# A change to a kernel

A Trainium2 kernel in raw Bass. Each change is traced through the code before it is run; then its result is given, and at the end why.

## The inputs

From the reference program:

~~~python
D_MODEL = 2048
BATCH = 1
SEQ = 256
DEPTH = 1
MEM_LEN = 256
HEAD_DIM = 64
RWKV_WIDTH = D_MODEL // 2
RWKV_HEADS = RWKV_WIDTH // HEAD_DIM
DECAY_LORA = max(32, int(round(1.8 * RWKV_WIDTH ** 0.5 / 32)) * 32)
AAA_LORA = max(32, int(round(1.8 * RWKV_WIDTH ** 0.5 / 32)) * 32)
GATE_LORA = max(32, int(round(0.6 * RWKV_WIDTH ** 0.8 / 32)) * 32)
GN_EPS = 64e-5
SWA_WIDTH = D_MODEL - RWKV_WIDTH
SWA_Q_HEADS = SWA_WIDTH // HEAD_DIM
SWA_KV_HEADS = max(1, SWA_Q_HEADS // 8)
SWA_GROUP = SWA_Q_HEADS // SWA_KV_HEADS
WINDOW = 128
BLOCK = 128
ROPE_THETA = 10000.0
SHIFT_COLS = 3 * RWKV_WIDTH + DECAY_LORA + AAA_LORA + GATE_LORA
SWA_COLS = SWA_WIDTH + 2 * SWA_KV_HEADS * HEAD_DIM
IN_COLS = SHIFT_COLS + SWA_COLS
XATTN_HEADS = 4
XATTN_HEAD_DIM = D_MODEL // XATTN_HEADS
D_FF = ((8 * D_MODEL // 3 + 255) // 256) * 256
RMS_EPS = 1e-6
NEG_INF = -1e30
kernel_name = 'hymba_rwkv7_swa_sink_macaron_layer'
~~~

The reference program's inputs, by name, type and shape:

~~~text
x: float32 [1, 256, 2048]
mem: float32 [1, 256, 2048]
f1_norm: float32 [1, 2048]
f1_gate: float32 [1, 2048, 5632]
f1_up: float32 [1, 2048, 5632]
f1_down: float32 [1, 5632, 2048]
mix_norm: float32 [1, 2048]
w_in: float32 [1, 2048, 4640]
b_in_attn: float32 [1, 1280]
rw_mu: float32 [1, 3360]
rw_w0: float32 [1, 1024]
rw_decay_up: float32 [1, 64, 1024]
rw_a0: float32 [1, 1024]
rw_aaa_up: float32 [1, 64, 1024]
rw_gate_up: float32 [1, 160, 1024]
rw_k_k: float32 [1, 1024]
rw_k_a: float32 [1, 1024]
rw_r_k: float32 [1, 16, 64]
rw_lnx_w: float32 [1, 1024]
rw_lnx_b: float32 [1, 1024]
attn_sinks: float32 [1, 16]
w_out: float32 [1, 2048, 2048]
b_out: float32 [1, 2048]
xa_norm: float32 [1, 2048]
mem_norm: float32 [1, 2048]
w_xq: float32 [1, 2048, 2048]
w_xkv: float32 [1, 2048, 4096]
w_xo: float32 [1, 2048, 2048]
f2_norm: float32 [1, 2048]
f2_gate: float32 [1, 2048, 5632]
f2_up: float32 [1, 2048, 5632]
f2_down: float32 [1, 5632, 2048]
final_norm: float32 [2048]
~~~

## The kernel

This version passes the check below. Parts that the changes do not touch are left out, as marked.

~~~python
from contextlib import ExitStack
import numpy as np
import concourse.bass as bass
from concourse import mybir
F32 = mybir.dt.float32
F32R = mybir.dt.float32r
ALU = mybir.AluOpType
ACT = mybir.ActivationFunctionType
AX_X = mybir.AxisListType.X
P = 128
D = 2048
T = 256
KT = D // P
# ... lines 14 to 18 left out
C = 1024
UN = C // P
# ... lines 21 to 25 left out
L = 64
# ... lines 27 to 29 left out
COLS = 2 * P
# ... lines 31 to 34 left out
STEPS = D_FF // COLS
# ... lines 36 to 105 left out
    def before(self, b, i=0, nb=0):
# ... lines 107 to 121 left out
def build(nc, A, out):
    W, B = Weights(), Blocks()
    full = [True] * 4
    V_UP1, B_UP1 = W.add(full, 2 * STEPS), B.add([0, 1], STEPS)
# ... lines 126 to 136 left out
    V_DOWN2, B_DOWN2 = W.add([True] * 11 + [False], 8), B.add([1, 0], 4)
    X1, MIX, MEM, XA, F2, FINAL = range(6)
    FILL_X, FILL_MIX, FILL_MEM, FILL_XA, FILL_F2 = range(5)
    ctx = ExitStack()
    with ctx:
# ... lines 142 to 144 left out
        def S(name):
            if name not in sems:
                sems[name] = ctx.enter_context(nc.semaphore(name))
            return sems[name]
        def need(eng, i, *names):
            for n in names:
                eng.wait_ge(S(n), i + 1)
# ... lines 152 to 160 left out
        sq = sb("sq", [P, 2, T])
        sqacc = sb("sqacc", [P, T])
        ones = sb("ones", [P, P])
        ident = sb("unit", [P, P])
        ms = sb("ms", [P, T])
        rstd = sb("rstd", [P, T])
        small = sb("small", [P, 152])
# ... lines 168 to 171 left out
        M = sb("M", [P, M_WORDS])
# ... lines 173 to 231 left out
        Yi = xview(1024, UN, P)
        gup = M[:, X0[0]:X0[0] + 2 * C].rearrange("p (a b) -> p a b", b=C)
# ... lines 234 to 238 left out
        Sc = view(512, UN, L)
# ... lines 240 to 244 left out
        KX = view(KT * T, KT, T)
        VX = view(2 * D, 2, D)
# ... lines 247 to 253 left out
        mid = ctx.enter_context(nc.psum_tensor("mid", [P, 4, 512], F32))
        bank = [mid[:, n, :] for n in range(4)]
        b8 = [bk.rearrange("p (u t) -> p u t", t=L) for bk in bank]
        b4 = [bk.rearrange("p (u t) -> p u t", t=P) for bk in bank]
        b2 = [bk.rearrange("p (u t) -> p u t", t=T) for bk in bank]
        two = [mid[:, 2 * n:2 * n + 2, :].rearrange("p b (u t) -> p (b u) t", t=P) for n in range(2)]
        dram_x = nc.dram_tensor("spill_x", (D, T), F32, kind="Internal").ap().rearrange("(t p) n -> p t n", p=P)
        dram_k = nc.dram_tensor("spill_k", (D, T), F32, kind="Internal").ap().rearrange("(t p) n -> p t n", p=P)
        dram_v = nc.dram_tensor("spill_v", (T, D), F32, kind="Internal").ap().rearrange("(t p) n -> p t n", p=P)
# ... lines 263 to 275 left out
        def pc(name, k=0):
            a = PCOL[name] + k
            return par[:, bass.ds(a, 1)] if not isinstance(a, int) else par[:, a:a + 1]
        def plain(eng):
            eng.sem_inc(S("passed"), 1)
        def per_unit(name):
            return par[:, PCOL[name]:PCOL[name] + UN].unsqueeze(2).to_broadcast([P, UN, L])
# ... lines 283 to 290 left out
        def load(sp, v, src, i=0, per=0):
            s, n = v % RING, W.uses(v, i, per)
            if W.count(v) > 1:
                sp.wait_ge(low_ready[s], n - 1)
                if not isinstance(i, int):
                    plain(sp)
            sp.dma_start(raw[:, s, :].rearrange("p (t n) -> p t n", n=src.shape[2]), src).then_inc(raw_landed[s], 16)
        def split_high(act, v, i=0, per=0):
            if W.missing(v):
                return
            s, n = v % RING, W.uses(v, i, per)
            act.wait_ge(raw_landed[s], 16 * n)
            if W.count(v) > 1:
                act.wait_ge(parts_used[s], n - 1)
            act.activation(parts[:, s, :, 0, :], raw[:, s, :].rearrange("p (t n) -> p t n", n=COLS), ACT.Copy)\
               .then_inc(high_ready[s], 1)
        def split_low(dve, v, i=0, per=0):
# ... lines 308 to 311 left out
            dve.tensor_tensor(parts[:, s, :, 1, :], raw[:, s, :].rearrange("p (t n) -> p t n", n=COLS),
                              parts[:, s, :, 0, :].bitcast(F32), ALU.subtract).then_inc(low_ready[s], 1)
        def ahead(split, eng, v, chunks, i=0, per=0):
            for j in range(chunks):
                split(eng, v + j + LEAD, i, per)
# ... lines 317 to 345 left out
        def copy_low(act, b, v_last, i=0, per=0):
            p = B.pair[b]
            act.wait_ge(parts_used[v_last % RING], W.uses(v_last, i, per))
            act.activation(low[:, p, :, :], acc[p][:, :, 1, :], ACT.Copy).then_inc(low_copied, 1)
        def add_low(dve, b, i=0, nb=0):
            p = B.pair[b]
            dve.wait_ge(low_copied, b + 1 + i * nb)
            dve.tensor_tensor(total[:, :, :], acc[p][:, :, 0, :], low[:, p, :, :], ALU.add).then_inc(bank_free[p], 1)
            dve.wait_ge(bank_free[p], 2 + B.before(b, i, nb))
        rb = rstd[:, :].unsqueeze(1).to_broadcast([P, 2, T])
        def fill_act(act, norm, gain, blk, src, fill):
            for e in range(2):
# ... lines 358 to 364 stand in the diff
            plain(act)
            act.activation(sq[:, :, :], src[:, bass.ds(2 * blk, 2), :], ACT.Square).then_inc(S("sq_ready"), 1)
        def fill_dve(dve, gain, blk, src, fill):
            dve.wait_ge(S("xs_high"), 8 * fill + blk + 1)
            for e in range(2):
                k = 2 * blk + e
                m = dve.scalar_tensor_tensor(xs[:, bass.ds(k, 1), 1, :], src[:, bass.ds(k, 1), :], pc(gain, k),
                                             xs[:, bass.ds(k, 1), 0, :].bitcast(F32), ALU.mult, ALU.subtract)
            m.then_inc(S("xs_ready"), 1)
        def filled(fill):
# ... lines 375 to 392 stand in the diff
                for e in range(2):
                    pe.matmul(to[:, 256 + e:257 + e], sqacc[:, e * P:(e + 1) * P], ones[:, 0:1],
                              start=True, stop=True)
            pe.matmul(to[:, 0:T], ones[:, :], sqacc[:, :], start=True, stop=True).then_inc(S("ms_ready"), 1)
        def norm_act(act, norm):
            act.wait_ge(S("ms_eps"), norm + 1)
            if norm == MEM:
                act.activation(small[:, 146:148], small[:, 144:146], ACT.Sqrt)
            act.activation(ms[:, :], ms[:, :], ACT.Sqrt).then_inc(S("root_ready"), 1)
        def norm_dve(dve, norm):
            dve.wait_ge(S("ms_ready"), norm + 1)
            to = bank[2 if norm == MEM else 0]
            if norm == MEM:
                dve.tensor_scalar(small[:, 144:146], to[:, 256:258], RMS_EPS, None, ALU.add)
            dve.tensor_scalar(ms[:, :], to[:, 0:T], RMS_EPS, None, ALU.add).then_inc(S("ms_eps"), 1)
            dve.wait_ge(S("root_ready"), norm + 1)
            if norm == MEM:
                dve.reciprocal(rcol[:, :], small[:, 146:148])
            dve.reciprocal(rstd[:, :], ms[:, :]).then_inc(S("dve_step"), 1)
# ... lines 412 to 415 left out
        def ffn_act(act, ffn, b0, v0, vend):
# ... lines 417 to 421 left out
            def up_part(b, v, step, i=0):
# ... lines 423 to 425 left out
                plain(act)
                act.activation(hs[:, bass.ds(step * 2, 2), 0, :], total[:, :, :], ACT.Copy)\
                   .then_inc(S("hidden_high"), 1)
            gate_part(b0, v0)
            with act.Fori(0, STEPS - 1) as i:
                ahead(split_high, act, v0 + 4, 4, i, 8)
                up_part(b0 + 1, v0 + 4, i, i)
                ahead(split_high, act, v0 + 8, 4, i, 8)
                gate_part(b0 + 2, v0 + 8, i)
            ahead(split_high, act, vend - 4, 4)
            up_part(b0 + 2 * STEPS - 1, vend - 4, STEPS - 1)
        def ffn_dve(dve, ffn, b0, v0, vend):
# ... lines 438 to 440 left out
            def up_part(b, step, i=0):
# ... lines 442 to 451 left out
                dve.tensor_tensor(hs[:, bass.ds(step * 2, 2), 1, :], total[:, :, :],
                                  hs[:, bass.ds(step * 2, 2), 0, :].bitcast(F32), ALU.subtract)\
                   .then_inc(S("hidden_split"), 1)
            gate_part(b0)
            with dve.Fori(0, STEPS - 1) as i:
                own.rounds(i, 2)
                ahead(split_low, dve, v0 + 4, 4, i, 8)
                up_part(b0 + 1, i, i)
                ahead(split_low, dve, v0 + 8, 4, i, 8)
                gate_part(b0 + 2, i)
            own.end(STEPS - 1)
            ahead(split_low, dve, vend - 4, 4)
            up_part(b0 + 2 * STEPS - 1, STEPS - 1)
        def ffn_pe(pe, ffn, b0, v0, vend, norm, fill):
            products(pe, b0, v0, 4, xs, filled(fill))
            norm_pe(pe, norm)
            with pe.Fori(0, STEPS - 1) as i:
# ... lines 469 to 475 left out
        def resid_act(act, res, b, v_last, blk, norm, gain, fill, i=0, per=0):
            copy_low(act, b, v_last, i, per)
            act.wait_ge(S("x_updated"), 8 * res + blk + 1)
            plain(act)
            if fill is None:
# ... lines 481 to 486 stand in the diff
            add_low(dve, b, i, nb)
            xx = x[:, bass.ds(2 * blk, 2), :]
            if bias:
                for e in range(2):
                    xe = x[:, bass.ds(2 * blk + e, 1), :]
                    m = dve.scalar_tensor_tensor(xe, total[:, e:e + 1, :], pc(bias, 2 * blk + e), xe, ALU.add, ALU.add)
            else:
                m = dve.scalar_tensor_tensor(xx, total[:, :, :], half, xx, ALU.mult, ALU.add)
            m.then_inc(S("x_updated"), 1)
            dve.wait_ge(S("x_updated"), 8 * res + blk + 1)
            if fill is not None:
                fill_dve(dve, gain, blk, x, fill)
        @block.sync
        def _(sp):
            def cols(name):
                return A[name].rearrange("(t p) n -> p t n", p=P)
            def piece(w, j, c0):
                return w[:, KC * j:KC * (j + 1), c0:c0 + COLS] if isinstance(c0, int) else \
                    w[:, KC * j:KC * (j + 1), bass.ds(c0, COLS)]
            def ffn(v_up, v_down, pre):
                wg, wu, wd = cols(pre + "_gate"), cols(pre + "_up"), cols(pre + "_down")
                for j in range(8):
                    load(sp, v_up + j, piece((wg, wu)[j // 4], j % 4, 0))
                with sp.Fori(0, STEPS - 1) as i:
                    for j in range(8):
                        load(sp, v_up + 8 + j, piece((wg, wu)[j // 4], j % 4, i * COLS + COLS), i, 8)
                with sp.Fori(0, 8) as i:
                    for j in range(11):
                        load(sp, v_down + j, piece(wd, j, i * COLS), i, 12)
            def square(v, name, c0=0, order=(0, 1, 2, 3)):
                w = cols(name)
                with sp.Fori(0, 8) as i:
                    for j in range(4):
                        load(sp, v + j, piece(w, order[j], i * COLS + c0), i, 4)
            ffn(V_UP1, V_DOWN1, "f1")
            win = cols("w_in")
            for b in range(4):
                for j in range(4):
# ... lines 525 to 531 stand in the diff
                load(sp, V_LORA + j, piece(win, j, LORA_COL))
            for j in range(2):
                load(sp, V_TAIL + j, win[:, 8 * j:8 * j + 8, TAIL_COL:TAIL_COL + P])
            with sp.Fori(0, 12) as i:
                for j in range(4):
                    load(sp, V_RKV + j, piece(win, j, i * COLS), i, 4)
            wkv = cols("w_xkv")
            for j in range(4):
                load(sp, V_MEM + j, piece(wkv, j, 0))
            with sp.Fori(0, TC - 1) as c:
                for m in range(1, 5):
                    for j in range(4):
                        load(sp, V_MEM + 4 * m + j, piece(wkv, j, mem_block(m, c)[1] * COLS), c, 16)
            for m in range(1, 4):
                for j in range(4):
                    load(sp, V_MEM + 4 * m + j, piece(wkv, j, mem_block(m, TC - 1)[1] * COLS), TC - 1, 16)
            square(V_OUT, "w_out", 0, (2, 3, 0, 1))
# ... lines 549 to 556 stand in the diff
        def _(pool):
            pool.memset(small[:, 140:141], 0.0).then_inc(bank_free[0], 1)
            pool.memset(small[:, 141:142], 0.0).then_inc(bank_free[1], 1)
            pool.memset(small[:, 142:143], 0.0).then_inc(S("sq_added"), 1)
            pool.memset(ones[:, :], 1.0 / D).then_inc(S("ones_ready"), 1)
            sum_squares(pool, X1)
            sum_squares(pool, MIX)
# ... lines 564 to 572 stand in the diff
            pool.dma_start(daw[0:64, :], A["rw_decay_up"]).then_inc(S("rw_tables"), 16)
            pool.dma_start(daw[64:128, :], A["rw_aaa_up"]).then_inc(S("rw_tables"), 16)
            pool.wait_ge(S("swa_done"), 4)
            pool.dma_start(dram_q, q_all).then_inc(S("y_spilled"), 16)
            for m in (Bh, Kh, Abd, AakT, Pm):
                pool.memset(m, 0.0).then_inc(S("rw_cleared"), 1)
            for p in range(2):
# ... lines 580 to 590 stand in the diff
                    .then_inc(S("X_pairs"), 1)
                need(pool, c, "X_pairs")
                pool.tensor_tensor(Xi, Xi, ident[:, :].unsqueeze(1).to_broadcast([P, UN, P]), ALU.add)
                for n in range(5):
                    if n:
                        pool.wait_ge(S("P_done"), c * 5 + n)
                    a = rwc["level"][0] + n * P
                    pool.tensor_tensor(Am, Araw, rwt[:, a:a + P].unsqueeze(1).to_broadcast([P, UN, P]), ALU.mult)\
                        .then_inc(S("Am"), 1)
            with pool.Fori(0, TC - 1) as c:
                masks(c)
# ... lines 602 to 608 stand in the diff
            pool.dma_start(x[:, 0:8, :], dram_x[:, 0:8, :]).then_inc(S("x_back"), 16)
            need(pool, 3, "gate_done")
            pool.dma_start(x[:, 8:16, :], dram_x[:, 8:16, :]).then_inc(S("x_back"), 16)
# ... lines 612 to 622 stand in the diff
            if kind == "pe":
                chunk_products(eng, b, v - j % 4, j % 4, 4, xs, None, i, 8, 2)
            elif kind == "act":
                split_high(eng, v + LEAD, i, 8)
                if j % 4 == 3:
                    copy_low(eng, b, v, i, 8)
            else:
                split_low(eng, v + LEAD, i, 8)
                if j % 4 == 3:
                    add_low(eng, b, i, 2)
                    shift_in(eng)
                    for e in range(2):
                        k = i * 4 + 2 * n + e
                        m = eng.scalar_tensor_tensor(rkv[:, bass.ds(k, 1), :], up[:, e:e + 1, :], pc("mu", k),
# ... lines 637 to 644 left out
        def mem_chunk(eng, kind, c, m, j, tiles=range(KC)):
# ... lines 646 to 650 left out
            elif kind == "act":
                split_high(eng, v + j + LEAD, c, 16)
                if j == 3:
                    copy_low(eng, b, v + 3, c, 16)
            else:
                split_low(eng, v + j + LEAD, c, 16)
                if j == 3:
                    add_low(eng, b, c, 4)
                    eng.wait_ge(kv_spilled[odd_one], c * 32 + 16 * (m // 2 + 1))
                    by = rcol[:, :].unsqueeze(2).to_broadcast([P, 2, T]) if by_token else rb
                    eng.tensor_tensor((gate, up)[odd_one][:, :, :], total[:, :, :], by, ALU.mult)\
                       .then_inc(S("kv_out"), 1)
        def mem_store(act, c, m):
            by_token, col = mem_block(m, c)
            act.wait_ge(S("kv_out"), c * 4 + m + 1)
            if by_token:
                dst = dram_v[:, :, bass.ds((col - 8) * COLS, COLS)]
            else:
                dst = dram_k[:, bass.ds(col * 2, 2), :]
            act.dma_start(dst, (gate, up)[m % 2][:, :, :]).then_inc(kv_spilled[m % 2], 16)
        XSCALE = float(D // 4) ** -0.5
        xmax, xneg, xsum, xrec = (small[:, 112 + 4 * n:116 + 4 * n] for n in range(4))
        mx, negm, es, sums, rden = (small[:, 72 + 8 * n:80 + 8 * n] for n in range(5))
        def halves(eng, dst, src, name, mask=None, scale=None):
            for h in range(2):
                rows, co = slice(h * HD, h * HD + HD), slice(h * L, h * L + L)
                if mask is not None:
                    m = eng.tensor_tensor(dst[rows, :, co], src[rows, :, :],
                                          mask[rows, :].unsqueeze(1).to_broadcast([HD, UN, L]), ALU.mult)
                elif scale is not None:
                    m = eng.tensor_tensor(dst[rows, :, co], src[rows, :, :], scale[rows, :, :], ALU.mult)
                elif eng is nc.scalar:
                    m = eng.activation(dst[rows, :, co], src[rows, :, :], ACT.Copy)
                else:
                    m = eng.tensor_copy(dst[rows, :, co], src[rows, :, :])
            if name:
                m.then_inc(S(name), 1)
        def bcast(table):
            return table.unsqueeze(1).to_broadcast([P, UN, L])
        def odd(m, b, e):
            return m.rearrange("p (n two b) -> p n two b", two=2, b=b)[:, :, e, :]
# ... lines 692 to 708 stand in the diff
                for u in range(2):
                    ahead(split_high, act, V_DOWN1 + 12 * u, 12, i, 24)
                    resid_act(act, 0, B_DOWN1 + u, V_DOWN1 + 12 * u + 10, 2 * i + u, MIX, "mix_norm", FILL_MIX, i, 24)
            ahead(split_high, act, V_Q, 4)
            norm_act(act, MIX)
            copy_low(act, B_Q, V_Q + 3)
            for b in range(1, 4):
                ahead(split_high, act, V_Q + 4 * b, 4)
                copy_low(act, B_Q + b, V_Q + 4 * b + 3)
            ahead(split_high, act, V_KV, 4)
            copy_low(act, B_KV, V_KV + 3)
            ahead(split_high, act, V_LORA, 4)
            copy_low(act, B_LORA, V_LORA + 3)
            need(act, 0, "v_turned", "vpad_cleared")
            for g in range(2):
                vp = vpad[:, g, :].rearrange("p (b e n) -> p b e n", b=2, e=2)
                for e in range(2):
                    m = act.activation(vp[:, :, e, e * HD:(e + 1) * HD],
                                       bank[1].rearrange("p (b n) -> p b n", n=P)[:, 0:2, g * HD:(g + 1) * HD],
                                       ACT.Copy)
            m.then_inc(S("vpad_ready"), 1)
            need(act, 0, "k_selected")
            act.activation(kpad, mid[:, 2:4, :].rearrange("p b (u t) -> p (b u) t", t=T), ACT.Copy)\
               .then_inc(S("kpad_ready"), 1)
            ahead(split_high, act, V_TAIL, 4)
            copy_low(act, B_TAIL, V_TAIL + 1)
# ... lines 735 to 741 stand in the diff
                square(act, MEM, i * 2, x)
                rkv_chunk(act, "act", i, 2)
                need(act, i, "sinks_less_max")
                act.activation(es, es, ACT.Exp).then_inc(S("sink_exp"), 1)
                for h in range(4):
                    act.activation(sc[:, h, 0:128], sc[:, h, 0:128], ACT.Exp, bias=negm[:, h:h + 1],
# ... lines 748 to 753 left out
                square(act, MEM, i * 2 + 1, x)
                need(act, i, "probs_turned")
                act.activation(pt, mid[:, 0:3, :].rearrange("p b (u t) -> p (b u) t", t=P), ACT.Copy)\
# ... lines 757 to 759 left out
            def prepare(n, step):
                if step == 0:
                    ts = bass.ds(n * L, L)
                    if not isinstance(n, int):
                        plain(act)
                    act.activation(tzc, lora[:, 0, ts], ACT.Copy).then_inc(S("tz_copied"), 1)
                    need(act, n, "kk_raw")
                    act.activation(t2, kk, ACT.Square).then_inc(S("kk_sq"), 1)
                if step == 1:
# ... lines 769 to 773 left out
                    act.activation(t2, b8[0], ACT.Sqrt).then_inc(S("kk_norm"), 1)
                if step == 2:
                    need(act, n, "cum_ready")
                    act.activation(Wx[:, :, 1:65], cum, ACT.Exp, scale=-DECAY)
                    act.activation(Winv, cum, ACT.Exp, scale=DECAY).then_inc(S("W_ready"), 1)
            def turn(n, *parts):
                for part in parts:
                    dst, src = ((Araw, two[0]), (Bh, two[1]), (Kh, two[0]), (Vc, b8[2]))[part]
                    need(act, n, ("A_prod", "B_turned", "K_turned", "V_turned")[part])
                    act.activation(dst, src, ACT.Copy).then_inc(S(("A_ready", "BT_ready", "KT_ready", "Vc_ready")[part]), 1)
            def scaled_blocks(n, *parts):
                ts = bass.ds(n * L, L)
# ... lines 786 to 790 left out
            def solve(c, more):
                for n in range(5):
                    act.wait_ge(S("P_done"), c * 5 + n + 1)
                    act.activation(Pm, two[0], ACT.Copy).then_inc(S("P_ready"), 1)
# ... lines 795 to 807 left out
            def mem_split(g):
                last = V_RKV + 44 + g
                act.wait_ge(parts_used[last % RING], W.uses(last))
                for e in range(2):
                    fill_act(act, MEM, "mem_norm", 2 * g + e, x, FILL_MEM)
# ... lines 813 to 832 left out
            norm_act(act, MEM)
# ... lines 834 to 839 left out
            def round_(c, more):
                solve(c, more)
                need(act, c, "R_done")
                act.activation(Rc, b8[0], ACT.Copy).then_inc(S("R_ready"), 1)
                mem(c, 5)
                need(act, c, "U_done")
                act.activation(Uc, b8[1], ACT.Copy).then_inc(S("U_ready"), 1)
                mem(c, 6)
                need(act, c, "y_done")
                act.activation(cum, b8[2], ACT.Copy).then_inc(S("y_copied"), 1)
                mem(c, 7)
                need(act, c, "S_new")
                halves(act, Sbd, Sc, None)
                need(act, c, "y_centred")
                act.activation(t2, t1, ACT.Square).then_inc(S("y_sq"), 1)
                mem(c, 8)
                need(act, c, "y_var")
                act.activation(t2, t2, ACT.Sqrt).then_inc(S("y_root"), 1)
# ... lines 858 to 866 left out
            with act.Fori(0, TC - 1) as c:
# ... lines 868 to 871 left out
            for g in range(2):
                act.activation(hs[:, YT0 + 8 + 4 * g:YT0 + 12 + 4 * g, 0, :], y_swa[:, 4 * g:4 * g + 4, :], ACT.Copy)\
                   .then_inc(S("y_high"), 1)
            for g in range(4):
                act.wait_ge(S("y_gated"), g + 1)
                act.activation(hs[:, YT0 + 2 * g:YT0 + 2 * g + 2, 0, :], rkv[:, 2 * g:2 * g + 2, :], ACT.Copy)\
                   .then_inc(S("y_high"), 1)
            with act.Fori(0, 4) as i:
                for u in range(2):
                    ahead(split_high, act, V_OUT + 4 * u, 4, i, 8)
                    resid_act(act, 1, B_OUT + u, V_OUT + 4 * u + 3, 2 * i + u, XA, "xa_norm", FILL_XA, i, 8)
            ahead(split_high, act, V_XQ, 4)
            norm_act(act, XA)
            copy_low(act, B_XQ, V_XQ + 3)
            with act.Fori(0, 3) as i:
                for u in range(1, 3):
                    ahead(split_high, act, V_XQ + 4 * u, 4, i, 8)
                    copy_low(act, B_XQ + u, V_XQ + 4 * u + 3, i, 8)
            ahead(split_high, act, V_XQ + 28, 4)
            copy_low(act, B_XQ + 7, V_XQ + 31)
            def x_exp(h):
                act.wait_ge(S("x_negmax"), h + 1)
                for q in range(2):
                    k = 2 * (h % 2) + q
                    m = act.activation(SX[:, k, :], b2[h % 2][:, q, :], ACT.Exp, scale=XSCALE,
                                       bias=xneg[:, k:k + 1], accum_out=xsum[:, k:k + 1])
                m.then_inc(S("x_exp"), 1)
            def x_out(h):
                act.wait_ge(S("x_turned"), h + 1)
                act.activation(PX[:, 2 * (h % 2):2 * (h % 2) + 2, :], b2[2], ACT.Copy).then_inc(S("x_probs"), 1)
                for g in range(2):
                    act.wait_ge(S("o_done"), 2 * h + g + 1)
                    a = YT0 + 4 * h + 2 * g
                    act.activation(hs[:, a:a + 2, 0, :], b2[3 - g], ACT.Copy).then_inc(S("o_high"), 1)
# ... lines 906 to 910 left out
            with act.Fori(0, 4) as i:
                for u in range(2):
                    ahead(split_high, act, V_XO + 4 * u, 4, i, 8)
                    resid_act(act, 2, B_XO + u, V_XO + 4 * u + 3, 2 * i + u, F2, "f2_norm", FILL_F2, i, 8)
            ahead(split_high, act, V_UP2, 4)
            norm_act(act, F2)
            ffn_act(act, 1, B_UP2, V_UP2, V_DOWN2)
# ... lines 918 to 927 stand in the diff
            dve.wait_ge(S("par_landed"), 16)
            for b in range(8):
                dve.wait_ge(S(f"x_landed{b // 2}"), 16)
                fill_dve(dve, "f1_norm", b, x, FILL_X)
                if b % 2:
                    split_low(dve, V_UP1 + b // 2)
            ahead(split_low, dve, V_UP1 + 1, 3)
            norm_dve(dve, X1)
            ffn_dve(dve, 0, B_UP1, V_UP1, V_DOWN1)
            with dve.Fori(0, 4) as i:
                for u in range(2):
                    ahead(split_low, dve, V_DOWN1 + 12 * u, 12, i, 24)
                    resid_dve(dve, 0, B_DOWN1 + u, 2 * i + u, "mix_norm", FILL_MIX, 0.5, None, i, 2)
            ahead(split_low, dve, V_Q, 4)
            norm_dve(dve, MIX)
            def scaled(b, dst, bias, k, name):
# ... lines 944 to 947 left out
                dve.tensor_tensor(dst, dst, par[:, a:a + 2].unsqueeze(2).to_broadcast([P, 2, T]), ALU.add)\
                   .then_inc(S(name), 1)
            scaled(B_Q, q_all[:, 0:2, :], "b_q", 0, "q_in")
            for b in range(1, 4):
                ahead(split_low, dve, V_Q + 4 * b, 4)
                scaled(B_Q + b, q_all[:, 2 * b:2 * b + 2, :], "b_q", 2 * b, "q_in")
            ahead(split_low, dve, V_KV, 4)
            scaled(B_KV, k_v, "b_kv", 0, "kv_in")
            ahead(split_low, dve, V_LORA, 4)
            dve.wait_ge(S("swa_tables"), 16)
            need(dve, 0, "k_swapped", "kv_in")
            dve.tensor_tensor(ktmp, bank[0][:, 0:T], sc_("sin"), ALU.mult)
# ... lines 960 to 962 left out
            def lora_part(b, dst, ntiles, mu):
# ... lines 964 to 966 left out
                for e in range(ntiles):
                    m = dve.scalar_tensor_tensor(dst[:, e, :], up[:, e, :], pc(mu, e), shifted[:, e, 1:257],
                                                 ALU.mult, ALU.add)
                m.then_inc(S("lora_ready"), 1)
            lora_part(B_LORA, lora[:, 0:2, :], 2, "mu_lora")
            ahead(split_low, dve, V_TAIL, 4)
            lora_part(B_TAIL, lora[:, 2:3, :], 1, "mu_tail")
            need(dve, 0, "vpad_ready")
            with dve.Fori(0, 4) as i:
                own.rounds(i, 11)
                qi = q_all[:, bass.ds(i * 2, 2), :]
# ... lines 978 to 980 left out
                cosb = sc_("cos").unsqueeze(1).to_broadcast([P, 2, T])
                sinb = sc_("sin").unsqueeze(1).to_broadcast([P, 2, T])
# ... lines 983 to 987 left out
                dve.tensor_scalar(vg, vpad[:, bass.ds(i // 2, 1), :].rearrange("p a (b n) -> p (a b) n", n=P), 1.0, None,
# ... lines 989 to 991 left out
                for h in range(4):
                    dve.wait_ge(S("swa_scores"), i * 4 + h + 1)
                    m = dve.scalar_tensor_tensor(sc[:, h, :], bank[h][:, 0:384], HD ** -0.5, sc_("band"),
# ... lines 995 to 1000 left out
                sink = par[:, bass.ds(i * 4 + PCOL["sinks"], 4)].unsqueeze(1).to_broadcast([P, 2, 4])
# ... lines 1002 to 1014 left out
                dve.tensor_tensor(sc[:, :, 0:128], sc[:, :, 0:128], rden[:, 0:4].unsqueeze(2).to_broadcast([P, 4, 128]),
                                  ALU.mult)
                dve.tensor_tensor(sc[:, :, 128:384], sc[:, :, 128:384],
                                  rden[:, 4:8].unsqueeze(2).to_broadcast([P, 4, 256]), ALU.mult)\
# ... lines 1019 to 1085 left out
            def solve(c, more):
                for n, b in enumerate(LEVELS):
                    dve.wait_ge(S("Y_more"), c * 5 + n + 1)
                    yo = Yi.rearrange("p u (n two b) -> p (u n) two b", two=2, b=b)[:, :, 1, :]
                    dve.tensor_tensor(yo, yo, bank[2].rearrange("p (n b) -> p n b", b=b), ALU.add)\
                       .then_inc(S("Y_level"), 1)
                    if n < 4:
                        dve.wait_ge(S("X_more"), c * 4 + n + 1)
                        xo = Xi.rearrange("p u (n two b) -> p (u n) two b", two=2, b=b)[:, :, 0, :]
                        dve.tensor_tensor(xo, xo, bank[3].rearrange("p (n b) -> p n b", b=b), ALU.add)\
# ... lines 1096 to 1099 left out
            def round_(c, more):
                ts = bass.ds(c * L, L)
# ... lines 1102 to 1111 left out
                dve.tensor_tensor(Sc, Sc, b8[3], ALU.add).then_inc(S("S_sum"), 1)
                need(dve, c, "S_sum")
                dve.tensor_tensor(Sc, Sc, WL.unsqueeze(2).to_broadcast([P, UN, L]), ALU.mult).then_inc(S("S_new"), 1)
# ... lines 1115 to 1131 left out
                else:
                    mem(c, 9, 10, 11)
                    for g in range(2):
                        need(dve, g, "y_high")
                        t = slice(YT0 + 8 + 4 * g, YT0 + 12 + 4 * g)
# ... lines 1137 to 1177 left out
            scale_b(0)
            values(8, 9, 10, 11)
            take_k(0)
            values(12)
            mem_split(0)
            values(13)
# ... lines 1184 to 1197 stand in the diff
                round_(c, True)
            own.end(TC - 1)
            round_(TC - 1, False)
            for g in range(4):
                need(dve, g, "gate_done")
                dve.tensor_tensor(rkv[:, 2 * g:2 * g + 2, :], rkv[:, 2 * g:2 * g + 2, :], b2[g], ALU.mult)\
                   .then_inc(S("y_gated"), 1)
            for g in range(4):
                need(dve, 2 + g, "y_high")
                t = slice(YT0 + 2 * g, YT0 + 2 * g + 2)
# ... lines 1208 to 1210 left out
            with dve.Fori(0, 4) as i:
                for u in range(2):
                    ahead(split_low, dve, V_OUT + 4 * u, 4, i, 8)
                    resid_dve(dve, 1, B_OUT + u, 2 * i + u, "xa_norm", FILL_XA, 1.0, "b_out", i, 2)
            ahead(split_low, dve, V_XQ, 4)
            norm_dve(dve, XA)
            def x_query(b, blk, i=0):
                add_low(dve, b, i, 2)
                dve.tensor_tensor(QX[:, bass.ds(2 * blk, 2), :], total[:, :, :], rb, ALU.mult).then_inc(S("xq_ready"), 1)
            x_query(B_XQ, 0)
            with dve.Fori(0, 3) as i:
                for u in range(1, 3):
                    ahead(split_low, dve, V_XQ + 4 * u, 4, i, 8)
                    x_query(B_XQ + u, 2 * i + u, i)
            ahead(split_low, dve, V_XQ + 28, 4)
# ... lines 1226 to 1233 left out
            def x_norm(h):
# ... lines 1235 to 1238 left out
                dve.tensor_tensor(SX[:, k:k + 2, :], SX[:, k:k + 2, :],
                                  xrec[:, k:k + 2].unsqueeze(2).to_broadcast([P, 2, T]), ALU.mult)\
# ... lines 1241 to 1254 left out
            with dve.Fori(0, 4) as i:
                for u in range(2):
                    ahead(split_low, dve, V_XO + 4 * u, 4, i, 8)
                    resid_dve(dve, 2, B_XO + u, 2 * i + u, "f2_norm", FILL_F2, 1.0, None, i, 2)
            ahead(split_low, dve, V_UP2, 4)
            norm_dve(dve, F2)
            ffn_dve(dve, 1, B_UP2, V_UP2, V_DOWN2)
            with dve.Fori(0, 3) as i:
                for u in range(2):
                    ahead(split_low, dve, V_DOWN2 + 12 * u, 12, i, 24)
                    resid_dve(dve, 3, B_DOWN2 + u, 2 * i + u, None, None, 0.5, None, i, 2)
            for u in range(6, 8):
# ... lines 1267 to 1276 stand in the diff
            pe.wait_ge(S("ident_landed"), 16)
            ffn_pe(pe, 0, B_UP1, V_UP1, V_DOWN1, X1, FILL_X)
            with pe.Fori(0, 4) as i:
                for u in range(2):
                    products(pe, B_DOWN1 + u, V_DOWN1 + 12 * u, 11, hs, hidden(0), i, 24, 2)
            products(pe, B_Q, V_Q, 4, xs, filled(FILL_MIX))
# ... lines 1283 to 1288 left out
            need(pe, 0, "kv_in")
            pe.matmul(bank[0][:, 0:T], sc_("swap"), k_v[:, 0, :], start=True, stop=True).then_inc(S("k_swapped"), 1)
            for e in range(2):
                m = pe.transpose(bank[1][:, e * P:(e + 1) * P], k_v[:, 1, e * P:(e + 1) * P], ident[:, :])
# ... lines 1293 to 1298 left out
            for t in range(KT):
# ... lines 1300 to 1306 left out
                m = pe.matmul(acc[0][:, 0, 1, :], parts[:, s, a, 1, c0:c0 + P], xs[:, t, 0, :],
                              start=False, stop=t == KT - 1, skip_group_check=True)
# ... lines 1309 to 1313 left out
            with pe.Fori(0, 4) as i:
# ... lines 1315 to 1317 left out
                pe.matmul(bank[0], sc_("swap"), q_all[:, bass.ds(i * 2, 2), :], start=True, stop=True)\
# ... lines 1319 to 1321 left out
                for h in range(4):
                    kp = kpad[:, bass.ds(i // 2 * 2 + h % 2, 1), :]
                    pe.matmul(bank[h][:, 0:128], qg[:, h // 2, 0:128], kp[:, :, 0:128], start=True, stop=True)
                    pe.matmul(bank[h][:, 128:384], qg[:, h // 2, 128:256], kp[:, :, :], start=True, stop=True)\
# ... lines 1326 to 1328 left out
                for piece in range(3):
                    for h in range(4):
                        m = pe.transpose(bank[piece][:, h * P:(h + 1) * P], sc[:, h, piece * P:(piece + 1) * P],
# ... lines 1332 to 1335 left out
                for e in range(2):
                    for q in range(2):
                        terms = [(0, o, 0) for o in range(2)] if q == 0 else \
                            [(blk, o, 1 + blk) for o in range(2) for blk in range(2)]
                        for n, (blk, o, piece) in enumerate(terms):
                            m = pe.matmul(b2[3][:, e, q * P:(q + 1) * P], vg[:, 2 * blk + o, :],
# ... lines 1342 to 1353 left out
            def prepare(n, step):
                if step == 0:
                    need(pe, n, "tz_copied")
                    for h in range(2):
                        rows = slice(64 * h, 64 * h + 64)
# ... lines 1359 to 1362 left out
                if step == 1:
                    need(pe, n, "kk_sq")
                    pe.matmul(bank[0], rc("same_head"), t2, start=True, stop=True).then_inc(S("kk_sum"), 1)
# ... lines 1366 to 1387 left out
            def solve(c, more):
                need(pe, c, "KT_ready", "Vc_ready", "Y_init")
                for n, b in enumerate(LEVELS):
# ... lines 1391 to 1398 left out
                    units(lambda u: two[0][:, u, :], lambda u: Am[:, u, :], lambda u: Yi[:, u, :], "P_done")
# ... lines 1400 to 1408 left out
            def round_(c, more):
                solve(c, more)
                for u in range(UN):
                    pe.matmul(b8[0][:, u, :], Abd[:, u, :], Sc[:, u, :], start=True, stop=False, skip_group_check=True)
# ... lines 1413 to 1418 left out
                units(lambda u: b8[1][:, u, :], lambda u: Yi[:, u, :], lambda u: Rc[:, u, :], "U_done")
# ... lines 1420 to 1436 left out
                pe.matmul(bank[0], rc("same_head"), cum, start=True, stop=True).then_inc(S("y_sum"), 1)
                need(pe, c, "rkr", "S_sum")
                pe.matmul(bank[3], rc("same_head"), Rc, start=True, stop=True).then_inc(S("bonus_sum"), 1)
                mem(c, 8)
                need(pe, c, "y_sq")
                pe.matmul(bank[1], rc("same_head"), t2, start=True, stop=True).then_inc(S("y_sqsum"), 1)
# ... lines 1443 to 1476 left out
            norm_pe(pe, MEM)
            values(15)
            mem_chunk(pe, "pe", 0, 0, 0)
            mem_chunk(pe, "pe", 0, 0, 1)
            prod_a(0)
            mem_chunk(pe, "pe", 0, 0, 2)
            pe.wait_ge(S("ms_eps"), MEM + 1)
            turn_b(0)
# ... lines 1485 to 1496 stand in the diff
                    u = 2 * g + e
                    pe.matmul(b2[g][:, e, :], gup[:, 0, u * P:(u + 1) * P], lora[:, 1, :], start=True, stop=False,
                              skip_group_check=True)
                    m = pe.matmul(b2[g][:, e, :], gup[:, 1, u * P:(u + 1) * P], lora[:, 2, :], start=False, stop=True,
                                  skip_group_check=True)
# ... lines 1502 to 1504 left out
            with pe.Fori(0, 4) as i:
                for u in range(2):
                    products(pe, B_OUT + u, V_OUT + 4 * u, 4, hs, mixed, i, 8, 2, first_tile=YT0, order=(2, 3, 0, 1))
            products(pe, B_XQ, V_XQ, 4, xs, filled(FILL_XA))
            norm_pe(pe, XA)
            with pe.Fori(0, 3) as i:
# ... lines 1511 to 1517 stand in the diff
                    pe.wait_ge(S("x_exp"), h - 1)
                for q in range(2):
                    for t in range(4):
                        m = pe.matmul(b2[h % 2][:, q, :], QX[:, 4 * h + t, q * P:(q + 1) * P], KX[:, 4 * h + t, :],
                                      start=t == 0, stop=t == 3)
                m.then_inc(S("x_scores"), 1)
            def x_out(h):
# ... lines 1525 to 1533 left out
                for g in range(2):
                    for e in range(2):
                        a = h * 512 + (2 * g + e) * P
                        for t in range(2):
                            m = pe.matmul(b2[3 - g][:, e, :], VX[:, t, a:a + P], PX[:, 2 * (h % 2) + t, :],
# ... lines 1539 to 1548 left out
            with pe.Fori(0, 4) as i:
                for u in range(2):
                    products(pe, B_XO + u, V_XO + 4 * u, 4, hs, attended, i, 8, 2, first_tile=YT0)
            ffn_pe(pe, 1, B_UP2, V_UP2, V_DOWN2, F2, FILL_F2)
            with pe.Fori(0, 4) as i:
                for u in range(2):
                    products(pe, B_DOWN2 + u, V_DOWN2 + 12 * u, 11, hs, hidden(1), i, 24, 2)
            norm_pe(pe, FINAL)
def kernel(**inputs):
# ... lines 1558 to 1563 left out
    arrays, A = {}, {}
    def dram(name, a):
        arrays[name] = _np.ascontiguousarray(a)
        A[name] = nc.dram_tensor(name, a.shape, _mybir.dt.from_np(a.dtype), kind="ExternalInput").ap()
# ... lines 1568 to 1570 left out
    columns_of = {
# ... lines 1572 to 1576 left out
        "sinks": _np.broadcast_to(f["attn_sinks"][0], (P, 16)), "final_norm": tiles(f["final_norm"]),
    }
    for n in ("f1_norm", "mix_norm", "mem_norm", "xa_norm", "f2_norm"):
# ... lines 1580 to 1585 left out
    dram("mem_t", f["mem"][0].T)
# ... lines 1587 to 1590 left out
    build(nc, A, out)
    r = _run(nc, [arrays], core_ids=[0])
    return _np.ascontiguousarray(r.results[0]["out_t"].T).reshape(1, T, D)
~~~

## The check

Each version is built for the chip and then run in the instruction-level simulator with its race detector on. The run must end, and the outputs must be finite and agree with the reference within bounds. A version can fail by a data race, a semaphore race, a deadlock, NaN or inf, wrong values, a read of memory that it has not written, or a refusal by the build. The simulator fills memory that was never written with NaN and refuses most reads of bytes that still belong to an earlier tile.

## Change 1, to the kernel above

~~~diff
--- before.py
+++ after.py
@@ -358,7 +358,7 @@
                 k = 2 * blk + e
                 m = act.activation(xs[:, bass.ds(k, 1), 0, :], src[:, bass.ds(k, 1), :], ACT.Copy, scale=pc(gain, k))
             m.then_inc(S("xs_high"), 1)
-            if norm != MEM:
+            if norm not in (X1, MEM):
                 square(act, norm, blk, src)
         def square(act, norm, blk, src):
             act.wait_ge(S("sq_added"), 16 * norm + 2 * blk + 1)
@@ -375,18 +375,25 @@
             def ready(pe, j):
                 pe.wait_ge(S("xs_ready"), 8 * fill + 2 * (j + 1))
             return ready
-        def sum_squares(pool, norm):
+        def sum_squares(pool, norm, blocks=8):
             if norm:
                 pool.wait_ge(S("ms_ready"), norm)
             pool.memset(sqacc[:, :], 0.0).then_inc(S("sq_cleared"), 1)
             pool.wait_ge(S("sq_cleared"), norm + 1)
-            with pool.Fori(0, 8) as blk:
+            with pool.Fori(0, blocks) as blk:
                 pool.wait_ge(S("sq_ready"), 8 * norm + blk + 1)
                 pool.tensor_tensor(sqacc[:, :], sqacc[:, :], sq[:, 0, :], ALU.add).then_inc(S("sq_added"), 1)
                 pool.wait_ge(S("sq_added"), 16 * norm + 2 * blk + 2)
                 pool.tensor_tensor(sqacc[:, :], sqacc[:, :], sq[:, 1, :], ALU.add).then_inc(S("sq_added"), 1)
                 pool.wait_ge(S("sq_added"), 16 * norm + 2 * blk + 3)
         def norm_pe(pe, norm):
+            if norm == FINAL:
+                pe.wait_ge(S("sq_added"), 16 * norm + 15)
+                pe.matmul(bank[0][:, 0:T], ones[:, :], sqacc[:, :], start=True, stop=False)
+                pe.wait_ge(S("sq_ready"), 8 * norm + 8)
+                pe.matmul(bank[0][:, 0:T], ones[:, :], sq[:, 0, :], start=False, stop=False)
+                pe.matmul(bank[0][:, 0:T], ones[:, :], sq[:, 1, :], start=False, stop=True).then_inc(S("ms_ready"), 1)
+                return
             pe.wait_ge(S("sq_added"), 16 * norm + 17)
             to = bank[2 if norm == MEM else 0]
             if norm == MEM:
@@ -481,6 +488,9 @@
                 act.wait_ge(S("sq_added"), 2 * (8 * norm + blk) + 1)
                 plain(act)
                 act.activation(sq[:, :, :], x[:, bass.ds(2 * blk, 2), :], ACT.Square).then_inc(S("sq_ready"), 1)
+                for e in range(2):
+                    xe = x[:, bass.ds(2 * blk + e, 1), :]
+                    act.activation(xe, xe, ACT.Copy, scale=pc(gain, 2 * blk + e))
             else:
                 fill_act(act, norm, gain, blk, x, fill)
         def resid_dve(dve, res, b, blk, gain, fill, half, bias=None, i=0, nb=0):
@@ -525,7 +535,7 @@
                     load(sp, V_Q + 4 * b + j, piece(win, j, Q_COL + COLS * b))
                 if b == 0:
                     sp.wait_ge(S("x_updated"), 8)
-                    sp.dma_start(dram_x, x[:, :, :]).then_inc(S("x_spilled"), 16)
+                sp.dma_start(dram_x[:, 4 * b:4 * b + 4, :], x[:, 4 * b:4 * b + 4, :]).then_inc(S("x_spilled"), 16)
             for j in range(4):
                 load(sp, V_KV + j, piece(win, j, KV_COL))
             for j in range(4):
@@ -549,8 +559,11 @@
             square(V_XQ, "w_xq")
             square(V_XO, "w_xo")
             ffn(V_UP2, V_DOWN2, "f2")
-            for g in range(4):
-                sp.wait_ge(S("out_ready"), g + 1)
+            for g in (0, 1, 3, 2):
+                if g == 3:
+                    sp.wait_ge(S("last_out_ready"), 1)
+                else:
+                    sp.wait_ge(S("out_ready"), g + 1)
                 sp.dma_start(out_v[:, 4 * g:4 * g + 4, :], x[:, 4 * g:4 * g + 4, :]).then_inc(S("stored"), 16)
             sp.wait_ge(S("stored"), 64)
         @block.gpsimd
@@ -564,9 +577,13 @@
             pool.dma_start(swt, A["swa_consts"]).then_inc(S("swa_tables"), 16)
             pool.memset(vpad[:, :, :], 0.0).then_inc(S("vpad_cleared"), 1)
             pool.memset(shifted[:, :, 0:1], 0.0).then_inc(S("shift_cleared"), 1)
-            pool.wait_ge(S("x_spilled"), 16)
             pool.wait_ge(S("xs_ready"), 8 * FILL_MEM)
-            pool.dma_start(x[:, :, :], A["mem_t"].rearrange("(t p) n -> p t n", p=P)).then_inc(S("mem_landed"), 16)
+            mem_in = A["mem_t"].rearrange("(t p) n -> p t n", p=P)
+            pool.wait_ge(S("x_spilled"), 64)
+            for g in range(4):
+                if g:
+                    need(pool, (0, 0, 0, 1)[g], ("", "kv_in", "lora_ready", "lora_ready")[g])
+                pool.dma_start(x[:, 4 * g:4 * g + 4, :], mem_in[:, 4 * g:4 * g + 4, :]).then_inc(S("mem_landed"), 16)
             sum_squares(pool, MEM)
             pool.wait_ge(S("swa_probs"), 4)
             pool.dma_start(rwt, A["rw_consts"]).then_inc(S("rw_tables"), 16)
@@ -580,11 +597,11 @@
                 pool.memset(small[:, 148 + p:149 + p], 0.0).then_inc(kv_spilled[p], 16)
             pool.wait_ge(S("rw_tables"), 48)
             pool.wait_ge(S("xs_ready"), 8 * FILL_MEM + 4)
-            pool.memset(Yi, 0.0).then_inc(S("Y_cleared"), 1)
+            pool.memset(Yi, 0.0).then_inc(S("pool_cleared"), 1)
             pool.wait_ge(S("rkv_ready"), 12)
             pool.memset(Vbd, 0.0)
             pool.memset(Sbd, 0.0)
-            pool.memset(Sc, 0.0).then_inc(S("state_cleared"), 1)
+            pool.memset(Sc, 0.0).then_inc(S("pool_cleared"), 1)
             def masks(c):
                 need(pool, c, "A_ready")
                 pool.tensor_tensor(Xi, Araw, rc("pair").unsqueeze(1).to_broadcast([P, UN, P]), ALU.mult)\
@@ -602,7 +619,7 @@
             masks(TC - 1)
             pool.dma_start(y_swa, dram_q).then_inc(S("y_back"), 16)
             pool.wait_ge(S("P_done"), 5 * TC)
-            pool.memset(gup[0:96, 1, :], 0.0).then_inc(S("gup_cleared"), 1)
+            pool.memset(gup[0:96, 1, :], 0.0).then_inc(S("pool_cleared"), 1)
             pool.dma_start(gup[:, 0, :], A["rw_gate_up"][0:128, :]).then_inc(S("gup_landed"), 16)
             pool.dma_start(gup[96:128, 1, :], A["rw_gate_up"][128:160, :]).then_inc(S("gup_landed"), 16)
             need(pool, TC - 1, "U_done")
@@ -612,11 +629,20 @@
             need(pool, 5, "y_split")
             for p in range(2):
                 pool.wait_ge(kv_spilled[p], 16 * 9)
-            pool.dma_start(KX, dram_k).then_inc(S("kv_back"), 16)
-            pool.dma_start(VX, dram_v).then_inc(S("kv_back"), 16)
+            for g in range(4):
+                pool.wait_ge(S("x_updated"), 8 + g + 1)
+                pool.dma_start(KX[:, 4 * g:4 * g + 4, :], dram_k[:, 4 * g:4 * g + 4, :]).then_inc(S("kv_back"), 16)
+            for g in range(4):
+                pool.wait_ge(S("x_updated"), 8 + 5 + g if g < 3 else 16)
+                pool.dma_start(VX[:, :, 512 * g:512 * g + 512], dram_v[:, :, 512 * g:512 * g + 512])\
+                    .then_inc(S("kv_back"), 16)
             sum_squares(pool, XA)
             sum_squares(pool, F2)
-            sum_squares(pool, FINAL)
+            sum_squares(pool, FINAL, 7)
+            pool.wait_ge(S("root_ready"), FINAL + 1)
+            pool.wait_ge(S("rstd_ready"), 1)
+            pool.tensor_tensor(x[:, 12:16, :], x[:, 12:16, :], rstd[:, :].unsqueeze(1).to_broadcast([P, 4, T]),
+                               ALU.mult).then_inc(S("last_out_ready"), 1)
         def rkv_chunk(eng, kind, i, j, n0=0):
             n = n0 + j // 4
             v, b = V_RKV + 4 * n0 + j, B_RKV + n
@@ -692,17 +718,26 @@
         @block.scalar
         def _(act):
             act.dma_start(par[:, :], A["params"]).then_inc(S("par_landed"), 16)
+            need(act, 0, "ones_ready")
+            act.activation(small[:, 150:151], ones[:, 0:1], ACT.Square)
             xin = A["x_t"].rearrange("(t p) n -> p t n", p=P)
             for g in range(4):
                 act.dma_start(x[:, 4 * g:4 * g + 4, :], xin[:, 4 * g:4 * g + 4, :]).then_inc(S(f"x_landed{g}"), 16)
             act.dma_start(ident[:, :], A["ident"]).then_inc(S("ident_landed"), 16)
             act.wait_ge(S("par_landed"), 16)
-            for b in range(8):
-                act.wait_ge(S(f"x_landed{b // 2}"), 16)
-                fill_act(act, X1, "f1_norm", b, x, FILL_X)
-                if b % 2:
-                    split_high(act, V_UP1 + b // 2)
-            ahead(split_high, act, V_UP1 + 1, 3)
+            for g in range(4):
+                act.wait_ge(S(f"x_landed{g}"), 16)
+                fill_act(act, X1, "f1_norm", 2 * g, x, FILL_X)
+                fill_act(act, X1, "f1_norm", 2 * g + 1, x, FILL_X)
+                split_high(act, V_UP1 + g)
+                if g:
+                    square(act, X1, 2 * g - 2, x)
+                    square(act, X1, 2 * g - 1, x)
+            split_high(act, V_UP1 + 4)
+            square(act, X1, 6, x)
+            square(act, X1, 7, x)
+            split_high(act, V_UP1 + 5)
+            split_high(act, V_UP1 + 6)
             norm_act(act, X1)
             ffn_act(act, 0, B_UP1, V_UP1, V_DOWN1)
             with act.Fori(0, 4) as i:
@@ -735,7 +770,7 @@
             need(act, 1, "lora_ready")
             act.activation(lora[0:64, 0, :], lora[0:64, 0, :], ACT.Tanh)
             act.activation(lora[:, 1:3, :], lora[:, 1:3, :], ACT.Sigmoid).then_inc(S("lora_act"), 1)
-            act.wait_ge(S("mem_landed"), 16)
+            act.wait_ge(S("mem_landed"), 64)
             with act.Fori(0, 4) as i:
                 for j in range(2):
                     rkv_chunk(act, "act", i, j)
@@ -918,10 +953,12 @@
             with act.Fori(0, 3) as i:
                 for u in range(2):
                     ahead(split_high, act, V_DOWN2 + 12 * u, 12, i, 24)
-                    resid_act(act, 3, B_DOWN2 + u, V_DOWN2 + 12 * u + 10, 2 * i + u, FINAL, None, None, i, 24)
+                    resid_act(act, 3, B_DOWN2 + u, V_DOWN2 + 12 * u + 10, 2 * i + u, FINAL, "final_norm", None, i, 24)
             for u in range(6, 8):
                 ahead(split_high, act, V_DOWN2 + 12 * u, 12)
-                resid_act(act, 3, B_DOWN2 + u, V_DOWN2 + 12 * u + 10, u, FINAL, None, None)
+                if u == 7:
+                    act.activation(small[:, 150:151], ones[:, 0:1], ACT.Sqrt)
+                resid_act(act, 3, B_DOWN2 + u, V_DOWN2 + 12 * u + 10, u, FINAL, "final_norm", None)
             norm_act(act, FINAL)
         @block.vector
         def _(dve):
@@ -1184,14 +1221,14 @@
             mem_split(1)
             values(14)
             mem_split(2)
-            need(dve, 0, "Y_cleared")
+            need(dve, 0, "pool_cleared")
             take_b(0)
             values(15)
             mem_split(3)
             norm_dve(dve, MEM)
             for j in range(4):
                 mem_chunk(dve, "dve", 0, 0, j)
-            need(dve, 0, "state_cleared")
+            need(dve, 1, "pool_cleared")
             take_v(0)
             with dve.Fori(0, TC - 1) as c:
                 own.rounds(c, 11)
@@ -1267,10 +1304,10 @@
                 ahead(split_low, dve, V_DOWN2 + 12 * u, 12)
                 resid_dve(dve, 3, B_DOWN2 + u, u, None, None, 0.5)
             norm_dve(dve, FINAL)
-            for k in range(KT):
-                m = dve.scalar_tensor_tensor(x[:, k, :], x[:, k, :], pc("final_norm", k), rstd[:, :], ALU.mult, ALU.mult)
-                if k % 4 == 3:
-                    m.then_inc(S("out_ready"), 1)
+            dve.sem_inc(S("rstd_ready"), 1)
+            for g in range(3):
+                dve.tensor_tensor(x[:, 4 * g:4 * g + 4, :], x[:, 4 * g:4 * g + 4, :],
+                                  rstd[:, :].unsqueeze(1).to_broadcast([P, 4, T]), ALU.mult).then_inc(S("out_ready"), 1)
         @block.tensor
         def _(pe):
             need(pe, 0, "ones_ready")
@@ -1485,12 +1522,12 @@
             turn_k(0)
             mem_chunk(pe, "pe", 0, 0, 3)
             turn_v(0)
-            need(pe, 0, "state_cleared")
+            need(pe, 1, "pool_cleared")
             with pe.Fori(0, TC - 1) as c:
                 round_(c, True)
             round_(TC - 1, False)
             pe.wait_ge(S("gup_landed"), 32)
-            need(pe, 0, "gup_cleared")
+            need(pe, 2, "pool_cleared")
             need(pe, TC - 1, "bonus", "y_var")
             for g in range(4):
                 for e in range(2):
@@ -1511,7 +1548,7 @@
                 for u in range(1, 3):
                     products(pe, B_XQ + u, V_XQ + 4 * u, 4, xs, None, i, 8, 2)
             products(pe, B_XQ + 7, V_XQ + 28, 4, xs)
-            pe.wait_ge(S("kv_back"), 32)
+            pe.wait_ge(S("kv_back"), 128)
             def x_scores(h):
                 pe.wait_ge(S("xq_ready"), 2 * h + 2)
                 if h >= 2:
~~~

### Trace

1. The hunks in diff order.
 - `fill_act`: the inline square is skipped for X1 as well as MEM.
 - `sum_squares`: gains a `blocks` count.
 - `norm_pe`: FINAL waits `sq_added` 16*5+15, then accumulates sqacc, sq[0] and sq[1] in bank[0].
 - `resid_act`: with fill None, x is scaled in place by `gain`.
 - SP: the spill to dram_x becomes four DMAs. The stores run in order 0, 1, 3, 2, with `last_out_ready` for g=3.
 - Pool: mem_t loads in four pieces. Three clear semaphores become `pool_cleared`. KX and VX load in eight DMAs behind `x_updated`. FINAL sums 7 blocks, and Pool scales x tiles 12..15.
 - ACT: dummy activations into small column 150, X1 squares moved, `mem_landed` 64, `final_norm` gain.
 - DVE: new names, `rstd_ready`, three `tensor_tensor` outputs.
 - PE: `pool_cleared` 2 and 3, `kv_back` 128.

2. X1 squares. `square` is called for blocks 0,1 at g=1, 2,3 at g=2, 4,5 at g=3, then 6,7. Their waits on `sq_added` run 1, 3, ... 15, and Pool supplies 1 at the start plus 2 per block. Could the early `split_high` of chunk 4 starve them? At most it needs PE to finish an early chunk. `ffn_pe` runs `products` before `norm_pe`, so that does not depend on the squares. All eight occur once, and `sq_ready` reaches 8.

3. FINAL sum. Entering norm 5, `sq_added` is 1+80 = 81. Seven blocks bring it to 95. Block 7's square waits 2*(40+7)+1 = 95, and PE waits 80+15 = 95, then `sq_ready` 48. One start=True and two start=False matmuls cover the same 256 columns of bank 0. The group adds sqacc and both halves of sq, each multiplied by 1/D, so the mean is complete.

4. In-place gain. Square reads x block blk, then ACT writes it. The Trainium skill's PSUM page calls the ScalarE queue strict FIFO, and the write follows the wait on `x_updated` 8*res+blk+1. The readers, DVE and Pool, wait `root_ready`, which a later ACT instruction raises. Pool also waits `rstd_ready`, a sequencer increment after the reciprocal. Does it follow completion? The end of `norm_dve` (412 to 415) is left out, so the printed lines leave that open. Pool's operands are SBUF and therefore legal for it.

5. Spill and mem load. The SP wait on `x_updated` 8 precedes four DMAs, 64 in all, and Pool waits 64 before overwriting x. Pool's earlier `sum_squares(pool, MIX)` also covers ACT's squares. The g=1 load waits `kv_in` 1; g=2 and g=3 wait `lora_ready` 1 and 2. Both are raised by DVE before the MEM fill, and the printed part of that path takes from Pool only work that Pool issued earlier. ACT waits 64 before reading x. No cycle shows here.

6. `pool_cleared`. Pool raises it after Yi (1), Sc (2) and gup (3). DVE waits 1 and 2, PE waits 2 and 3. The `need(i)` values are i+1, so indices 0, 1, 2 match. One producer raises it in program order.

7. Column 150 of small. The first write precedes the MEM phase and the second falls in the last down projection. If `rcol`, whose definition is left out, lay there, its use in the MEM phase would be separated from both writes by the residual chain. The source `ones` is awaited through `ones_ready`.

8. KX and VX loads. Pool now runs:
 `pool.wait_ge(S("x_updated"), 8 + g + 1)` for g = 0..3, that is 9, 10, 11, 12, then 13, 14, 15, 16 for VX. Only afterwards comes `sum_squares(pool, XA)`. Who raises `x_updated` past 8? `resid_dve` with res 1, once per block. Can all eight blocks finish while Pool has not started summing XA?

9. ACT in the OUT loop, block 0 (i=0, u=0). `copy_low` raises `low_copied`. ACT waits `x_updated` 9, then `fill_act(act, XA, ...)` writes xs and, XA not being X1 or MEM, calls `square`. With XA = 3 the wait is `sq_added` 48+0+1 = 49. After X1, MIX and MEM the count is 1+48 = 49, so this passes and `sq_ready` becomes 25.

10. Block 1 (u=1). `copy_low` runs, DVE raises `x_updated` to 10, and ACT passes its wait on 10. The square then waits `sq_added` 48+2+1 = 51. The count is 49. Raising it to 51 takes Pool's two adds for XA block 0, inside `sum_squares(pool, XA)`.

11. Pool at that moment. It passed 9 and 10, issued two KX DMAs, and stands at g=2, `x_updated` 11. That value needs DVE on block 2: `add_low` first waits `low_copied` one higher, raised only by ACT's `copy_low` for block 2. That instruction sits in ACT's i=1 trip, behind the blocked square of block 1.

12. Is there another source? The printed `x_updated` increments are only `m.then_inc` in `resid_dve`. `sq_added` increments are Pool's initial memset and `sum_squares`. SP and PE feed weights and products but raise neither. The cycle is Pool (`x_updated` 11, has 10) → DVE (`low_copied` for block 2) → ACT (`sq_added` 51, has 49) → Pool. Before the change Pool waited here on `kv_spilled` and `y_split`, then entered the XA sum, so ACT was served. No timing avoids the cycle: every link is a count reached only through the next one.

13. PE's later `kv_back` 128 equals eight DMAs of 16, but only two are issued. The out stores wait 1, 2, `last_out_ready` 1 and 3, which match three `out_ready` increments; they lie after the stall.

14. Weighing. The semaphore counts, squares and merged clears earlier in the program close. The `rstd_ready` question lies after the output projection and is open only through left-out lines. The three-engine cycle at output-projection block 2 is certain on every schedule and is met first. The forecast is a hang.

Verdict before the run: it deadlocks (chance of passing: 3 in 100).

### Result

The version deadlocked.

~~~text
DeadlockException: Deadlock detected!
simulate(): machine quiescent with 38 timeline(s) still parked — deadlock:
  core 0 I-2245: parked on SemWait { wait: SyncWait { sync_type: semaphore, id: 128, ant_name: Some("sq_added"), wait_mode: sem_ge_reg, wait_value: None, wait_reg: Some("Activation_tmp_2231") }, receive_overhead_ns: 4 }
  core 0 I-4184: parked on SemWait { wait: SyncWait { sync_type: semaphore, id: 107, ant_name: Some("high_ready3"), wait_mode: sem_ge_reg, wait_value: None, wait_reg: Some("DVE_tmp_4181") }, receive_overhead_ns: 7 }
  core 0 I-530: parked on SemWait { wait: SyncWait { sync_type: semaphore, id: 111, ant_name: Some("low_ready3"), wait_mode: sem_ge_reg, wait_value: None, wait_reg: Some("SP_tmp_527") }, receive_overhead_ns: 0 }
  core 0 I-7973: parked on SemWait { wait: SyncWait { sync_type: semaphore, id: 111, ant_name: Some("low_ready3"), wait_mode: sem_ge_reg, wait_value: None, wait_reg: Some("PE_tmp_7970") }, receive_overhead_ns: 29 }
[cut]
~~~

## Why change 1 failed

Another version passed the same check. Against the failing version (the hunks that bear on the fault; one other is left out):

~~~diff
--- before.py
+++ after.py
@@ -375,17 +375,24 @@
             def ready(pe, j):
                 pe.wait_ge(S("xs_ready"), 8 * fill + 2 * (j + 1))
             return ready
-        def sum_squares(pool, norm, blocks=8):
-            if norm:
-                pool.wait_ge(S("ms_ready"), norm)
-            pool.memset(sqacc[:, :], 0.0).then_inc(S("sq_cleared"), 1)
-            pool.wait_ge(S("sq_cleared"), norm + 1)
-            with pool.Fori(0, blocks) as blk:
+        def sum_squares(pool, norm, blocks=8, beside=None):
+            def block_squares(blk):
                 pool.wait_ge(S("sq_ready"), 8 * norm + blk + 1)
                 pool.tensor_tensor(sqacc[:, :], sqacc[:, :], sq[:, 0, :], ALU.add).then_inc(S("sq_added"), 1)
                 pool.wait_ge(S("sq_added"), 16 * norm + 2 * blk + 2)
                 pool.tensor_tensor(sqacc[:, :], sqacc[:, :], sq[:, 1, :], ALU.add).then_inc(S("sq_added"), 1)
                 pool.wait_ge(S("sq_added"), 16 * norm + 2 * blk + 3)
+            if norm:
+                pool.wait_ge(S("ms_ready"), norm)
+            pool.memset(sqacc[:, :], 0.0).then_inc(S("sq_cleared"), 1)
+            pool.wait_ge(S("sq_cleared"), norm + 1)
+            if beside:
+                for blk in range(blocks):
+                    beside(blk)
+                    block_squares(blk)
+            else:
+                with pool.Fori(0, blocks) as blk:
+                    block_squares(blk)
         def norm_pe(pe, norm):
             if norm == FINAL:
                 pe.wait_ge(S("sq_added"), 16 * norm + 15)
@@ -629,14 +638,11 @@
             need(pool, 5, "y_split")
             for p in range(2):
                 pool.wait_ge(kv_spilled[p], 16 * 9)
-            for g in range(4):
-                pool.wait_ge(S("x_updated"), 8 + g + 1)
-                pool.dma_start(KX[:, 4 * g:4 * g + 4, :], dram_k[:, 4 * g:4 * g + 4, :]).then_inc(S("kv_back"), 16)
-            for g in range(4):
-                pool.wait_ge(S("x_updated"), 8 + 5 + g if g < 3 else 16)
-                pool.dma_start(VX[:, :, 512 * g:512 * g + 512], dram_v[:, :, 512 * g:512 * g + 512])\
-                    .then_inc(S("kv_back"), 16)
-            sum_squares(pool, XA)
+            def kv_piece(g):
+                k, v = slice(2 * g, 2 * g + 2), slice(COLS * g, COLS * (g + 1))
+                pool.dma_start(KX[:, k, :], dram_k[:, k, :]).then_inc(S("kv_back"), 16)
+                pool.dma_start(VX[:, :, v], dram_v[:, :, v]).then_inc(S("kv_back"), 16)
+            sum_squares(pool, XA, 8, kv_piece)
             sum_squares(pool, F2)
             sum_squares(pool, FINAL, 7)
             pool.wait_ge(S("root_ready"), FINAL + 1)
@@ -1548,7 +1554,7 @@
                 for u in range(1, 3):
                     products(pe, B_XQ + u, V_XQ + 4 * u, 4, xs, None, i, 8, 2)
             products(pe, B_XQ + 7, V_XQ + 28, 4, xs)
-            pe.wait_ge(S("kv_back"), 128)
+            pe.wait_ge(S("kv_back"), 256)
             def x_scores(h):
                 pe.wait_ge(S("xq_ready"), 2 * h + 2)
                 if h >= 2:
~~~

In the output projection, Pool issues KX pieces behind `pool.wait_ge(S("x_updated"), 8 + g + 1)` before it reaches `sum_squares(pool, XA)`.

DVE raises `x_updated` to 9 and 10 for blocks 0 and 1, so Pool issues two DMAs and stops at 11. ACT's square for XA block 0 needs `sq_added` 16\*3+1 = 49, which is there. Block 1 needs 51, and only Pool's XA sum, still unissued, adds those two. This fits the parked ACT wait on `sq_added`; the message prints no value.

ACT therefore never issues the next trip's `split_high`. DVE's next trip begins with `ahead(split_low, ...)` and parks on `high_ready3`, so `x_updated` never becomes 11. PE and SP park on `low_ready3`. The printed part of the message does not show Pool's wait; 11 is the likely one.

The rule comes from the code: one engine's queue runs in order, and a wait there must not depend on work queued behind it.

`beside(blk)` followed by `block_squares(blk)` issues each piece between sums, and `kv_piece` has no `x_updated` wait. That removes the cycle rather than silencing the check. Eight pieces of two DMAs give PE's 8\*2\*16 = 256. The passing kernel loaded KX and VX with no such wait.

A chip would hang too, since unsatisfiable semaphore waits are a cause of hangs in the Trainium skill's hang-debugging page (not run).

The trace in hindsight. Steps 8 to 11 decided it: Pool has `x_updated` 10 and wants 11, ACT has `sq_added` 49 and wants 51.

Step 12 is false in one link: "DVE (`low_copied` for block 2)". DVE stops earlier, in `ahead(split_low, ...)`, on `high_ready3`. Step 11 skips that call in "`add_low` first waits `low_copied`". The cycle through ACT is unchanged.

Step 4 left `rstd_ready` open on left-out lines; the run stopped before it, and no printed hunk of the passing version changes that increment (one hunk is left out). Step 4 also closed the in-place scaling on strict FIFO, which is issue order and not a completion wait; this run does not test it. Step 7 rested on the left-out place of `rcol`.

Step 13 agrees by count, since two DMAs give 32, below 128, but PE parks on `low_ready3` and the message shows nothing of `kv_back`.

To carry over. When waits on a consumer's progress are put in front of a helper engine's loop, count how far that consumer can get without the loop. Follow each engine's first blocked instruction in queue order, weight splits included.
